# A change to a kernel

A Trainium2 kernel in Tile. Each change is traced through the code before it is run; then its result is given, and at the end why.

## The inputs

From the reference program:

~~~python
D_MODEL = 1024
BATCH = 1
SEQ = 2048
DEPTH = 1
DEC_BATCH = 8
DEC_SEQ = 8
PAST_LEN = 16384
PAGE_SIZE = 128
D_MIX = D_MODEL
D_A = D_MIX // 2
D_B = D_MIX - D_A
A_HEADS = 4
A_HEAD_DIM = D_A // A_HEADS
A_CONV = 4
A_CHUNK = 128
B_CONV = 31
N_MEM = 256
X_HEADS = 4
X_HEAD_DIM = D_MODEL // X_HEADS
D_FF = 2816
F_CONV = 3
EPS = 1e-6
IN_COLS = 2 * D_A + 2 * A_HEADS + 2 * D_B
kernel_name = "hymba_mlstm_conformer_convffn_step"
~~~

The reference program's inputs, by name, type and shape:

~~~text
x_prompt: float32 [1, 2048, 1024]
x_sample: float32 [8, 8, 1024]
mem_prompt: float32 [1, 256, 1024]
state_mlstm_C: float32 [1, 8, 4, 128, 128]
state_mlstm_n: float32 [1, 8, 4, 128]
state_mlstm_m: float32 [1, 8, 4]
state_mlstm_conv: float32 [1, 8, 3, 512]
state_conv: float32 [1, 8, 30, 512]
state_ffn_conv: float32 [1, 8, 2, 2816]
cache_mem_k: float32 [1, 8, 256, 4, 256]
cache_mem_v: float32 [1, 8, 256, 4, 256]
norm_mix: float32 [1, 1024]
w_in: float32 [1, 1024, 2056]
a_conv_w: float32 [1, 4, 512]
a_conv_b: float32 [1, 512]
a_wq: float32 [1, 4, 128, 128]
a_wk: float32 [1, 4, 128, 128]
a_wv: float32 [1, 4, 128, 128]
a_bi: float32 [1, 4]
a_bf: float32 [1, 4]
a_hnorm: float32 [1, 4, 128]
b_conv_w: float32 [1, 31, 512]
b_conv_b: float32 [1, 512]
b_ln_g: float32 [1, 512]
b_ln_b: float32 [1, 512]
w_out: float32 [1, 1024, 1024]
norm_x: float32 [1, 1024]
norm_mem: float32 [1, 1024]
x_wq: float32 [1, 1024, 1024]
x_wk: float32 [1, 1024, 1024]
x_wv: float32 [1, 1024, 1024]
x_wo: float32 [1, 1024, 1024]
norm_ffn: float32 [1, 1024]
f_wup: float32 [1, 1024, 5632]
f_conv_w: float32 [1, 3, 2816]
f_conv_b: float32 [1, 2816]
f_wdown: float32 [1, 2816, 1024]
norm_final: float32 [1024]
~~~

## The kernel

This version passes the check below. Parts that the changes do not touch are left out, as marked.

~~~python
# ... lines 1 to 4 stand in the diff
from concourse.masks import make_identity
from concourse._compat import with_exitstack
F32 = mybir.dt.float32
F32R = mybir.dt.float32r
I32 = mybir.dt.int32
BF16 = mybir.dt.bfloat16
AF = mybir.ActivationFunctionType
ALU = mybir.AluOpType
AX = mybir.AxisListType
PSUM = bass.MemoryType.PSUM
DRAM = bass.MemoryType.DRAM
P = 128
D = 1024
KT = D // P
L = 2048
NB, NS = 8, 8
S = NB * NS
H = 4
DA = 512
# ... lines 24 to 29 stand in the diff
FT = FF // P
EPS = 1e-6
CH = 256
NCH = L // CH
NT = L // P
# ... lines 35 to 37 left out
C_BLOCKS = [((0, 6, 0), (384, 384)), ((6, 5, 0), (384, 256)), ((11, 5, 1), (384, 320))]
@with_exitstack
def trunk_kernel(ctx: ExitStack, tc: tile.TileContext, i: dict, o: list):
    nc = tc.nc
    V, A, G, T, SY = nc.vector, nc.scalar, nc.gpsimd, nc.tensor, nc.sync
# ... lines 43 to 48 left out
    def dram(name, shape):
        return dr.tile(shape, F32, name=name, tag=name)
# ... lines 51 to 54 left out
    def act(out, in_, func, scale=1.0, bias=0.0, accum=None):
        if accum is None:
            A.activation(out, in_, func, bias=bias, scale=scale)
        else:
            A.activation(out, in_, func, bias=bias, scale=scale, accum_out=accum)
    def stt(out, in0, s, in1, op0, op1):
        V.scalar_tensor_tensor(out=out, in0=in0, scalar=s, in1=in1, op0=op0, op1=op1)
    def tt(out, a, b, op, eng=None):
        (eng or V).tensor_tensor(out=out, in0=a, in1=b, op=op)
    def ts(out, a, s1, op0, s2=None, op1=None, eng=None):
        if op1 is None:
            (eng or V).tensor_scalar(out=out, in0=a, scalar1=s1, scalar2=None, op0=op0)
        else:
            (eng or V).tensor_scalar(out=out, in0=a, scalar1=s1, scalar2=s2, op0=op0, op1=op1)
    def rsqrt(y, v, t, eng):
        ts(y.bitcast(I32), v.bitcast(I32), -0.5, ALU.mult, 1597463007.0, ALU.add, eng)
        for _ in range(3):
# ... lines 72 to 75 left out
    def transpose(out, in_):
        n = in_.shape[0]
        T.transpose(out, in_, ident[:n, :n])
    def mm(out, lhsT, rhs, start=True, stop=True):
        T.matmul(out, lhsT, rhs, start=start, stop=stop)
    def mm3(out, w, x, first, last):
        mm(out, w[0], x[0], first, False)
        mm(out, w[0], x[1], False, False)
        mm(out, w[1], x[0], False, last)
    ab = ExitStack()
    sm = ab.enter_context(tc.tile_pool(name="sm", bufs=4))
    keeps = ExitStack()
    keep = keeps.enter_context(tc.tile_pool(name="keep", bufs=1))
    cvs = ExitStack()
    cw = cvs.enter_context(tc.tile_pool(name="cw", bufs=1))
    mc = cvs.enter_context(tc.tile_pool(name="mc", bufs=1))
    phs = ExitStack()
    xtp = big = None
    def phase(name, nx, wide, narrow):
        nonlocal xtp, big
        phs.close()
        xtp = phs.enter_context(tc.tile_pool(name="x" + name, bufs=nx, reuse_waits="tile"))
# ... lines 98 to 122 stand in the diff
        raw = xtp.tile([P, D], F32, name="xt", tag="xt")
        off = 0
        for key, ap, r in parts:
            SY.dma_start(raw[off:off + r, :P], ap)
            rows[key] = (name, off)
            off += r
        pt = tps()
        transpose(pt[:, :tot], raw[:tot, :P])
        t = cst.tile([P, tot], F32, name=name)
        V.tensor_copy(t, pt[:, :tot])
# ... lines 133 to 146 left out
    def col(key, j=0):
        name, off = rows[key]
        return cols[name][:, off + j:off + j + 1]
# ... lines 150 to 153 left out
    def load_w(pool, src, width=D, bufs=None, gain=None):
        out = []
        for c in range(0, width, 512):
            raw = sm.tile([P, 512], F32, name="raw", tag="raw", bufs=2)
            SY.dma_start(raw, src[:, c:c + 512])
            w = pool.tile([P, 2, 512], F32R, name="wt", tag="wt", bufs=bufs)
            split(w[:, 0], w[:, 1], raw, gain)
            out.append(w)
        return out
    def norm_tiles(xts, junk):
        n = len(xts)
        ss = sm.tile([P, 4], F32, name="ss", tag="ss")
        if any(nt < P for _, nt in xts):
            G.memset(ss, 1.0)
        for j, (t, nt) in enumerate(xts):
            act(junk[:nt], t[:nt], AF.Square, accum=ss[:nt, j:j + 1])
        r = sm.tile([P, 4], F32, name="r", tag="r")
        tmp = sm.tile([P, 4], F32, name="tmp", tag="tmp")
        v = sm.tile([P, 4], F32, name="v", tag="v")
        ts(v[:, :n], ss[:, :n], 1.0 / D, ALU.mult, EPS, ALU.add, G)
        rsqrt(r[:, :n], v[:, :n], tmp[:, :n], G)
        return r
    def make_h(xts, gkey, dst, tps):
        r = norm_tiles(xts, dst.rearrange("p z k n -> p (z k n)")[:, :D])
        c = 0
        for j, (t, nt) in enumerate(xts):
            act(t[:nt], t[:nt], AF.Copy, scale=r[:nt, j:j + 1])
        n = sum(nt for _, nt in xts)
        kk = 1 if gkey or n > 256 else 2
        for k in range(0, KT, kk):
            pt = tps()
            for z in range(kk):
                c = z * n
                for t, nt in xts:
                    transpose(pt[:, c:c + nt], t[:nt, (k + z) * P:(k + z + 1) * P])
                    c += nt
            pv = pt[:, :kk * n].rearrange("p (k t) -> p k t", k=kk)
            split(dst[:, 0, k:k + kk, :n], dst[:, 1, k:k + kk, :n], pv, col(gkey, k) if gkey else None)
    def load_x(p_src, s_src, ch):
        out = []
        for j in range(2):
            t = xtp.tile([P, D], F32, name="xt", tag="xt")
            SY.dma_start(t, p_src(2 * ch + j))
            out.append((t, P))
        if ch == 0:
            t = xtp.tile([P, D], F32, name="xt", tag="xt")
            SY.dma_start(t[:S], s_src)
            out.append((t, S))
        return out
    def gemm_fm(pt, wts, m0, h, n):
        for k in range(KT):
            w, c = wts[k][m0 // 512], m0 % 512
            mm3(pt[:, :n], (w[:, 0, c:c + P], w[:, 1, c:c + P]),
                (h[:, 0, k, :n], h[:, 1, k, :n]), k == 0, k == KT - 1)
    def gemm_tm(pt, a, c0, nt, wts, half):
        for k in range(KT):
            mm3(pt[:nt, :], (a[:, 0, k, c0:c0 + nt], a[:, 1, k, c0:c0 + nt]),
                (wts[k][half][:, 0], wts[k][half][:, 1]),
                k == 0, k == KT - 1)
    def htile(ch):
        if ch % 2 == 0:
            return big[0].tile([P, 2, KT, CH + S], F32R, name="ha", tag="ha")
        return big[1].tile([P, 2, KT, CH], F32R, name="hb", tag="hb")
    def split(hi, lo, src, gain=None):
        if gain is None:
            A.copy(hi, src)
            tt(lo, src, f(hi), ALU.subtract)
        else:
            act(hi, src, AF.Copy, scale=gain)
            stt(lo, src, gain, f(hi), ALU.mult, ALU.subtract)
    u_d = [[dram(f"u{c}_{b}", [P, CH]) for b in range(NCH)] for c in range(H)]
    us_d = [dram(f"us{c}", [P, NB, HB + NS]) for c in range(H)]
    to_d = [dram(f"to{t}", [P, H, P if t < NT else S]) for t in range(NT + 1)]
    ax_d = [dram(f"ax{c}", [P, H, CH]) for c in range(NCH)]
# ... lines 228 to 237 stand in the diff
    ut = wa1.enter_context(tc.tile_pool(name="ut", bufs=2, side="right", reuse_waits="tile"))
    def load_in(c0):
        return [load_w(wp1, w_in[k * P:(k + 1) * P, c0:c0 + DA], DA, gain=col("g_mix", k)) for k in range(KT)]
    b8 = keep.tile([P, 2, 8], F32, name="b8")
# ... lines 242 to 244 left out
    wg = keep.tile([P, KT, 16], F32R, name="wg")
    gall = keep.tile([P, NT, 8], F32, name="gall")
    gsm = keep.tile([S, 8], F32, name="gsm")
    axs = keep.tile([P, H, NB, 3 + NS], F32, name="axs")
# ... lines 249 to 253 left out
        st = xtp.tile([P, D], F32, name="xt", tag="xt")
        SY.dma_start(st[:24, :DA], i["state_mlstm_conv"][0].rearrange("b j c -> (b j) c"))
        pt = tps()
# ... lines 257 to 261 left out
            st = xtp.tile([P, D], F32, name="xt", tag="xt")
# ... lines 263 to 266 left out
            uh = xtp.tile([P, D], F32, name="xt", tag="xt")
# ... lines 268 to 308 left out
    def gates_tm_part(ch, xts, h, n):
        gT = gTs.pop(ch)
        pt = tps()
        for j, (_, nt) in enumerate(xts):
            transpose(pt[:nt, j * 16:(j + 1) * 16], gT[:, j * P:j * P + nt])
        pv = pt[:, :32].rearrange("p (j g) -> p j g", j=2)
# ... lines 315 to 355 left out
    wqkv = mc.tile([P, 3, H, P], F32, name="wqkv")
    for j, key in enumerate(("a_wq", "a_wk", "a_wv")):
# ... lines 358 to 362 left out
    stt_t = mc.tile([P, H, P + 1], F32, name="stt_t")
# ... lines 364 to 369 left out
        act(e, ax, AF.Exp, scale=-1.0)
# ... lines 371 to 378 left out
        ts(lf, x, 0.0, ALU.min, eng=G)
# ... lines 380 to 424 left out
    def input_part(ch):
        xts = xts0 if ch == 0 else load_x(lambda t: xp[t * P:(t + 1) * P, :], xs, ch)
# ... lines 427 to 429 left out
    cur = input_part(0)
    first_loads()
    for ch in range(NCH):
# ... lines 433 to 435 left out
        for part in order:
# ... lines 437 to 440 left out
            elif ch + 1 < NCH:
                nxt = input_part(ch + 1)
        cur = nxt
    wa1.close()
    def ln_swish(cvo, nt, c0, cat):
        pt = cvlps()
# ... lines 447 to 469 left out
    def conv_taps(ot, acc, src, c, view=lambda x: x):
        side_ = cw.tile([P, CH], F32, name="cside", tag="cside", bufs=2)[:, :ot.shape[1]]
        act(view(acc), src(0), AF.Identity, scale=col("bcw", c), bias=col("bcb", c))
        act(view(side_), src(1), AF.Copy, scale=col("bcw", H + c))
        for j in range(2, 1 + CONV_G):
            pr = cw.tile([P, CH], F32, name="cprod", tag="cprod", bufs=2)[:, :ot.shape[1]]
            act(view(pr), src(j), AF.Copy, scale=col("bcw", j * H + c))
            tt(side_, side_, pr, ALU.add, G)
        for j in range(1 + CONV_G, CONV_B):
            stt(view(acc), src(j), col("bcw", j * H + c), view(acc), ALU.mult, ALU.add)
        tt(ot, side_, acc, ALU.add)
# ... lines 481 to 488 stand in the diff
                load(ue, c)
                ot = cw.tile([P, CH], F32, name="cvo", tag="cvo", bufs=6)
                conv_taps(ot[:, :nt], acc[:, z, :nt], lambda j: src(ue, j), c, view)
                cvo.append(ot)
        with tc.high_priority() if first else nullcontext():
            for j, cat in enumerate(outs):
# ... lines 495 to 504 left out
    def conv_sample():
        def bt(x):
            return x.rearrange("p (b t) -> p b t", b=NB)
        conv_all(lambda ue, c: SY.dma_start(bt(ue), us_d[c]), S, lambda ue, j: bt(ue)[:, :, j:j + NS], bt,
                 cat_d[NT:])
    conv_block(0)
# ... lines 511 to 526 stand in the diff
    def head_tail(pool, nd, nt, w, emt):
        dn = nd[:nt, :, :, P]
        hw = pool.tile([P, 6, w, 4], F32, name="hw", tag="hw")
# ... lines 530 to 532 left out
        V.reciprocal(rd, ab_)
        for j in range(w):
            for hh in range(H):
                junk = m2.tile([P, P], BF16, name="jk", tag="jk", bufs=1)
                act(junk[:nt], nd[:nt, j, hh, :P], AF.Square, accum=ss[:, j, hh:hh + 1])
# ... lines 538 to 546 left out
        pt = mlps()
        for hh in range(H):
# ... lines 549 to 553 left out
    def conv4(acc, ext, view=lambda x: x):
# ... lines 555 to 564 left out
    QKS = (0.5, 0.5 * P ** -0.5)
    def values_of(v, nt, src):
        pt = mlps()
        for hh in range(H):
# ... lines 569 to 571 left out
    def decay(dm, k, q, Mb, a, nt, capt, qi=None):
        pm = mlps()
        for hh in range(H):
            mm(pm[:nt, hh * nt:(hh + 1) * nt], Mb[:nt, hh:hh + 1].to_broadcast([nt, nt]), negi[:nt, :nt])
        for hh in range(H):
# ... lines 577 to 581 left out
        pt = mlps()
        for hh in range(H):
# ... lines 584 to 586 left out
        pt = mlps()
        for hh in range(H):
            transpose(pt[:nt, hh * P:(hh + 1) * P], k[:, hh])
        for hh in range(H):
            act(kw[:nt, hh], pt[:nt, hh * P:(hh + 1) * P], AF.Copy, scale=wdec[:, hh:hh + 1])
    def recur(nd, qi, v, dm, kw, t):
        for pr in range(2):
# ... lines 594 to 604 left out
    def sample_mlstm():
        def stile(name, w):
            return smp.tile([P, H, w], F32, name=name + "_s", tag=name)
        with tc.tile_pool(name="smp", bufs=1, reuse_waits="tile") as smp:
# ... lines 609 to 624 left out
            mcv = xtp.tile([P, D], F32, name="xt", tag="xt")
# ... lines 626 to 687 left out
            acc = stile("acc", S)
# ... lines 689 to 697 left out
            dm, kw = stile("dm", S), stile("kw", P)
# ... lines 699 to 748 left out
            nd = smp.tile([P, 1, H, P + 1], F32, name="nd_s")
            pt = mlps()
            for hh in range(H):
                transpose(pt[:S, hh * P:(hh + 1) * P], itr[:, hh, :S])
            for hh in range(H):
                act(nd[:S, 0, hh, :P], pt[:S, hh * P:(hh + 1) * P], AF.Copy, scale=exs[:, 0, hh:hh + 1])
            V.tensor_copy(nd[:S, 0, :, P], qd)
            for pr in range(2):
                pn = mlps()
                for z in range(2):
                    hh = 2 * pr + z
                    mm(pn[:S, z * 129:z * 129 + 129], dm[:S, hh, :S], v[:S, hh])
                tt(nd[:S, 0, 2 * pr:2 * pr + 2], nd[:S, 0, 2 * pr:2 * pr + 2],
# ... lines 762 to 767 stand in the diff
        raw = xw.tile([P, KT, P], F32, name="craw", tag="xt")
        SY.dma_start(raw[:, :, :nt], cat_d[t])
        ct = ctp.tile([P, 2, KT, P], F32R, name="ct", tag="ct")
        split(ct[:, 0, :, :nt], ct[:, 1, :, :nt], raw[:, :, :nt])
        xt = xw.tile([P, D], F32, name="xt", tag="xt")
        SY.dma_start(xt[:nt], xp[t * P:(t + 1) * P, :] if t < NT else xs)
        for half in range(2):
            pt = mmps()
            gemm_tm(pt, ct, 0, nt, wout, half)
            hs = slice(half * 512, half * 512 + 512)
# ... lines 778 to 783 stand in the diff
        t = m1.tile([P, H, 3 + CH], F32, name="axe", tag="axe")
        SY.dma_start(t[:, :, 3:], ax_d[ch])
        if ch == 0:
            G.memset(t[:, :, :3], 0.0)
        else:
            SY.dma_start(t[:, :, :3], ax_d[ch - 1][:, :, CH - 3:])
# ... lines 790 to 808 stand in the diff
        t, c = 2 * ch + j, slice(j * P, j * P + P)
        v = m2.tile([P, H, P + 1], F32, name="vv", tag="vv")
        values_of(v, P, lambda hh: axe[ch][:, hh, 3 + j * P:3 + j * P + P])
        dm = m2.tile([P, H, P], F32, name="dm", tag="dm")
        qi = m2.tile([P, H, P], F32, name="qi", tag="qi")
        kw = m2.tile([P, H, P], F32, name="kw", tag="kw")
        decay(dm, k[:, :, c], q[:, :, c], Mx[:, t], av[:, t], P, cap, qi)
        weighted_k(kw, k[:, :, c], P, ex[:, 1, t])
        pend[t] = (qi, v, dm, kw, t)
    nds = {}
    def recur_part(ch, j):
# ... lines 820 to 825 stand in the diff
            qkv_part(ch)
        if ch + 1 < NCH:
            conv_part(ch + 1)
        for j in range(2):
            if 0 < ch <= NCH:
                recur_part(ch - 1, j)
            if ch < NCH:
                pre_part(ch, j)
            if ch > 1:
# ... lines 835 to 843 stand in the diff
        if ch % 2 == 0 and CONV_1A + ch // 2 - 1 in range(CONV_1A, NCH):
# ... lines 845 to 856 stand in the diff
    V.tensor_copy(n4r[:4, :P], pt[:4, :P])
    SY.dma_start(n_p[0, 0], n4r[:4, :P])
    SY.dma_start(m_p[0], m0q[0:1, NT])
    pt = mlps()
    for c in range(H):
        transpose(pt[:3, c * P:(c + 1) * P], axe[NCH - 1][:, c, CH:CH + 3])
    mcv = xtp.tile([P, D], F32, name="xt", tag="xt")
    V.tensor_copy(mcv[:3, :DA], pt[:3, :])
    SY.dma_start(mconv_p[0, 0], mcv[:3, :DA])
# ... lines 866 to 1092 stand in the diff
    carry = fc.tile([P, FT, 2], F32, name="carry")
    G.memset(carry, 0.0)
    fst = fc.tile([P, FT, 2 * NB], F32, name="fst")
    fsr = i["state_ffn_conv"][0].rearrange("b j c -> (b j) c")
    for q0 in range(0, FT, 8):
# ... lines 1098 to 1104 stand in the diff
    cy_s = fc.tile([P, FT, 2 * NB], F32, name="cy_s")
    def load_fm(src):
        w = wtp.tile([P, 2, KT, P], F32R, name="wt", tag="wt")
        raw = sm.tile([P, KT, P], F32, name="raw", tag="raw", bufs=2)
        SY.dma_start(raw, src.rearrange("(k p) m -> p k m", p=P))
        split(w[:, 0], w[:, 1], raw)
# ... lines 1111 to 1120 stand in the diff
        hcs, ti = [], 0
        for n in chunks:
            hc = f2.tile([P, 2, KT, 384], F32R, name="hc", tag="hc")
            xts, c = [], 0
            while c < n:
                tid, nt = tiles[ti]
                t = f2.tile([P, D], F32, name="xt", tag="xt", bufs=3)
                SY.dma_start(t[:nt], x2_d[tid])
                xts.append((t, nt))
                c += nt
                ti += 1
            make_h(xts, "g_ffn", hc, ftp)
            hcs.append((hc, n))
        return hcs, tiles, ntile * P, smp
    nxt = block_input(C_BLOCKS[0])
    for bi in range(len(C_BLOCKS)):
        hcs, tiles, npr, smp = nxt
        ntok = npr + (S if smp else 0)
        ys = []
        for tid, nt in tiles:
# ... lines 1141 to 1144 left out
        for gsz in UP_GROUPS:
# ... lines 1146 to 1185 left out
            for fi in range(fbase, fbase + gsz):
                w = wtp.tile([P, 2, D], F32R, name="wt", tag="wt")
                raw = sm.tile([P, D], F32, name="raw", tag="raw", bufs=2)
# ... lines 1189 to 1191 left out
            if fbase + gsz == FT and bi + 1 < len(C_BLOCKS):
                nxt = block_input(C_BLOCKS[bi + 1])
            c = 0
            for (tid, nt), yt in zip(tiles, ys):
                for half in range(2):
                    pt = fps()
                    hs = slice(half * 512, half * 512 + 512)
                    for z in range(gsz):
                        mm3(pt[:nt, :], (hts[z][:, 0, c:c + nt], hts[z][:, 1, c:c + nt]),
                            (wds[z][:, 0, hs], wds[z][:, 1, hs]), z == 0, z == gsz - 1)
                    tt(yt[:nt, hs], yt[:nt, hs], pt[:nt], ALU.add)
                c += nt
            fbase += gsz
        for (tid, nt), yt in zip(tiles, ys):
            r = norm_tiles([(yt, nt)], f2.tile([P, D], BF16, name="junk", tag="junk", bufs=1))
            stt(yt[:nt], yt[:nt], r[:nt, 0:1], nf[:nt], ALU.mult, ALU.mult)
            SY.dma_start(y_prompt[0, tid * P:(tid + 1) * P, :] if tid < NT
                         else y_sample.rearrange("b t d -> (b t) d"), yt[:nt])
# ... lines 1210 to 1216 stand in the diff
            V.tensor_copy(t[:nr, :nq * P], pt[:nr, :nq * P])
            SY.dma_start(dst[:, q0 * P:(q0 + nq) * P], t[:nr, :nq * P])
def gemm_fm_k(mm3, pt, w, h, n):
    for k in range(KT):
        mm3(pt[:, :n], (w[:, 0, k], w[:, 1, k]), (h[:, 0, k, :n], h[:, 1, k, :n]), k == 0, k == KT - 1)
_INS = ['x_prompt', 'x_sample', 'mem_prompt', 'state_mlstm_C', 'state_mlstm_n', 'state_mlstm_m',
        'state_mlstm_conv', 'state_conv', 'state_ffn_conv', 'cache_mem_k', 'cache_mem_v', 'norm_mix', 'w_in',
        'a_conv_w', 'a_conv_b', 'a_wq', 'a_wk', 'a_wv', 'a_bi', 'a_bf', 'a_hnorm', 'b_conv_w', 'b_conv_b',
        'b_ln_g', 'b_ln_b', 'w_out', 'norm_x', 'norm_mem', 'x_wq', 'x_wk', 'x_wv', 'x_wo', 'norm_ffn', 'f_wup',
        'f_conv_w', 'f_conv_b', 'f_wdown', 'norm_final']
_OUTS = [(1, L, D), (NB, NS, D),
# ... lines 1228 to 1246 left out
~~~

## The check

Each version is built for the chip and then run in the instruction-level simulator with its race detector on. The run must end, and the outputs must be finite and agree with the reference within bounds. A version can fail by a data race, a semaphore race, a deadlock, NaN or inf, wrong values, a read of memory that it has not written, or a refusal by the build. The simulator fills memory that was never written with NaN and refuses most reads of bytes that still belong to an earlier tile. Tile gives a tile its slot at its first write; tiles of one tag take their slots in the order in which the code first writes them, while other ready work may be reordered; a deadlock over slots is found when the kernel is built. The race detector takes semaphore waits and drains, with what follows from them, as order. Queue order serves between TensorE's matmuls and transposes, except in the row-tile case below; on another engine it does not order a compute instruction's write after an earlier compute instruction's read, whatever the distance. It also counts as data races, when nothing orders them, two engines on one PSUM bank and 32-partition quadrant, reads included; two matmuls from different row tiles of one tiling mode into one bank and quadrant; and two Pool instructions in which different Q7 cores both read or both write the same 16 partitions, the cores being counted from each operand's start partition. A wait on an engine's compute instruction covers its earlier compute instructions. Most reads of SBUF or PSUM bytes last written under another tensor's name are refused, padding included.

## Change 1, to the kernel above

~~~diff
--- before.py
+++ after.py
@@ -1,4 +1,5 @@
 from contextlib import ExitStack, nullcontext
+from itertools import cycle
 import concourse.bass as bass
 import concourse.tile as tile
 from concourse import mybir
@@ -24,6 +25,8 @@
 CONV_A, CONV_B, CONV_F = 4, 31, 3
 CONV_G = 8
 CONV_1A = 6
+FOLD_STEPS = 4
+PS_BANKS = {"A": 3, "B": 1, "C": 1, "D": 2, "E": 1}
 HB = CONV_B - 1
 M = 256
 FF = 2816
@@ -98,25 +101,14 @@
         if wide or narrow:
             big = [phs.enter_context(tc.tile_pool(name=f"h{name}{z}", bufs=1, reuse_waits="tile")) for z in "ab"]
     phase("1", 3, 1, 1)
-    pscs = ExitStack()
-    psc = pscs.enter_context(tc.tile_pool(name="psc", bufs=1, space=PSUM))
-    cv_tags = {"cvl": ("cvl", 1), "cva": ("cva", 2)}
-    pss = ExitStack()
-    psn = {}
-    ps = None
-    def psum(name, **bufs):
-        nonlocal ps
-        pss.close()
-        ps = pss.enter_context(tc.tile_pool(name=name, bufs=2, space=PSUM, reuse_waits="tile"))
-        psn.clear()
-        psn.update(bufs)
-    psum("ps1", mm=3, tp=2)
-    def bank(tag):
-        return lambda: ps.tile([P, 512], F32, name=tag, tag=tag, bufs=psn[tag])
-    mmps, tps, mlps, mrps, ndps, kvps = [bank(t) for t in ("mm", "tp", "ml", "mr", "nd", "kv")]
-    def cvlps():
-        tag, n = cv_tags["cvl"]
-        return psc.tile([P, 512], F32, name="cvl", tag=tag, bufs=n)
+    ps = ctx.enter_context(tc.tile_pool(name="ps", bufs=1, space=PSUM))
+    def banks(*tags):
+        turn = cycle(tags)
+        def get():
+            tag = next(turn)
+            return ps.tile([P, 512], F32, name="ps" + tag, tag=tag, bufs=PS_BANKS[tag])
+        return get
+    mmps, tps, cvlps, cvaps = banks("A"), banks("B", "C"), banks("E"), banks("D")
     rows = {}
     def vec_cols(name, parts):
         tot = sum(r for _, _, r in parts)
@@ -228,10 +220,8 @@
     cat_d = [dram(f"cat{t}", [P, KT, P if t < NT else S]) for t in range(NT + 1)]
     x1_d = [dram(f"x1_{t}", [P if t < NT else S, D]) for t in range(NT + 1)]
     x2_d = [dram(f"x2_{t}", [P if t < NT else S, D]) for t in range(NT + 1)]
-    q_d = [dram(f"q{c}", [P, KT, CH]) for c in range(NCH)]
-    qs_d = dram("qs", [P, KT, S])
-    mk_d = [dram(f"mk{t}", [P, D]) for t in range(2)]
-    mv_d = [dram(f"mv{t}", [P, D]) for t in range(2)]
+    wf_d = [dram(f"wf{k}", [P, D]) for k in range(KT)]
+    mo_d = [dram(f"mo{k}", [P, D]) for k in range(KT)]
     w_in = i["w_in"][0]
     wa1 = ExitStack()
     wp1 = wa1.enter_context(tc.tile_pool(name="wp1", bufs=32, side="right", reuse_waits="tile"))
@@ -481,8 +471,7 @@
     def conv_all(load, nt, src, view, outs, first=True):
         cvo = []
         for pr in range(2):
-            tag, n = cv_tags["cva"]
-            acc = psc.tile([P, 2, CH], F32, name="cva", tag=tag, bufs=n)
+            acc = cvaps().rearrange("p (z t) -> p z t", z=2)
             for z in range(2):
                 c = 2 * pr + z
                 ue = cw.tile([P, NB * (HB + NS)], F32, name="ue", tag="ue", bufs=2)
@@ -511,16 +500,11 @@
     conv_sample()
     for b in range(1, CONV_1A):
         conv_block(b)
-    pss.close()
-    pscs.close()
-    psc = pscs.enter_context(tc.tile_pool(name="psc2", bufs=1, space=PSUM, reuse_waits="tile"))
-    cv_tags = {"cvl": ("cv", 1), "cva": ("cv", 1)}
-    psum("ps2", ml=3, nd=1, mr=1, mm=2)
     phs.close()
-    wos = ExitStack()
-    wpo = wos.enter_context(tc.tile_pool(name="wpo", bufs=16, side="right", reuse_waits="tile"))
-    xtp = xw = wos.enter_context(tc.tile_pool(name="xw", bufs=4, side="right", reuse_waits="tile"))
-    ctp = wos.enter_context(tc.tile_pool(name="ctp", bufs=2, side="right", reuse_waits="tile"))
+    mlps, ndps, mrps, mmps, cvlps = banks("A"), banks("B"), banks("C"), banks("D"), banks("E")
+    cvaps = cvlps
+    xws = ExitStack()
+    xtp = xw = xws.enter_context(tc.tile_pool(name="xw", bufs=6, side="right", reuse_waits="tile"))
     ml = ExitStack()
     m1 = ml.enter_context(tc.tile_pool(name="m1", bufs=2, reuse_waits="tile"))
     m2 = ml.enter_context(tc.tile_pool(name="m2", bufs=2, reuse_waits="tile"))
@@ -762,6 +746,85 @@
                    pn[:S, :258].rearrange("p (z e) -> p z e", z=2), ALU.add)
             head_tail(smp, nd, S, 1, exs[:, 1:2])
             head_out(nd[:, 0], S, to_d[NT], cat_d[NT])
+    def fold_memory():
+        with tc.tile_pool(name="kva", bufs=1, side="right", reuse_waits="tile") as kva, \
+                tc.tile_pool(name="kvb", bufs=1, side="right", reuse_waits="tile") as kvb:
+            def rowt():
+                return kvb.tile([P, D], F32, name="row", tag="row", bufs=3)
+            def pairt():
+                return kvb.tile([P, 2, D], F32R, name="pair", tag="pair", bufs=2)
+            xts = []
+            for j in range(2):
+                t = xtp.tile([P, D], F32, name="xt", tag="xt")
+                SY.dma_start(t, i["mem_prompt"][0, j * P:(j + 1) * P, :])
+                xts.append((t, P))
+            hm = kva.tile([P, 2, KT, M], F32R, name="hm")
+            make_h(xts, None, hm, mmps)
+            for key, out in (("x_wk", memk_p), ("x_wv", memv_p)):
+                mT = kvb.tile([P, 2, KT, M], F32R, name="mT", tag="mT")
+                for half in range(2):
+                    hs = slice(half * 512, half * 512 + 512)
+                    yield
+                    pts = [mmps() for _ in range(2)]
+                    for k in range(KT):
+                        w = load_w(kva, i[key][0][k * P:(k + 1) * P, hs], 512, 3, gain=col("g_mem", k))[0]
+                        for j in range(2):
+                            c = slice(j * P, j * P + P)
+                            mm3(pts[j], (hm[:, 0, k, c], hm[:, 1, k, c]), (w[:, 0], w[:, 1]), k == 0, k == KT - 1)
+                    for j in range(2):
+                        t = rowt()
+                        V.tensor_copy(t[:, :512], pts[j])
+                        SY.dma_start(out[0, 0, j * P:(j + 1) * P].rearrange("m h d -> m (h d)")[:, hs], t[:, :512])
+                        pt = mmps()
+                        for k in range(4):
+                            transpose(pt[:, k * P:(k + 1) * P], t[:, k * P:(k + 1) * P])
+                        ks, js = slice(4 * half, 4 * half + 4), slice(j * P, j * P + P)
+                        split(mT[:, 0, ks, js], mT[:, 1, ks, js], pt.rearrange("p (k m) -> p k m", k=4))
+                if key == "x_wk":
+                    for r in range(KT):
+                        yield
+                        raw = rowt()
+                        SY.dma_start(raw, i["x_wq"][0][r * P:(r + 1) * P, :])
+                        wT = pairt()
+                        for half in range(2):
+                            pt = mmps()
+                            hs = slice(half * 512, half * 512 + 512)
+                            for k in range(4):
+                                transpose(pt[:, k * P:(k + 1) * P], raw[:, half * 512 + k * P:half * 512 + (k + 1) * P])
+                            split(wT[:, 0, hs], wT[:, 1, hs], pt)
+                        wf = rowt()
+                        for half in range(2):
+                            pt = mmps()
+                            for z in range(2):
+                                for kt in range(2):
+                                    k = 4 * half + 2 * z + kt
+                                    c = slice(k * P, k * P + P)
+                                    mm3(pt[:, z * M:(z + 1) * M], (wT[:, 0, c], wT[:, 1, c]),
+                                        (mT[:, 0, k], mT[:, 1, k]), kt == 0, kt == 1)
+                            act(wf[:, half * 512:half * 512 + 512], pt, AF.Copy, scale=col("g_x", r))
+                        SY.dma_start(wf_d[r], wf)
+                else:
+                    for hh in range(H):
+                        yield
+                        ws = []
+                        for kt in range(2):
+                            raw = rowt()
+                            k = 2 * hh + kt
+                            SY.dma_start(raw, i["x_wo"][0][k * P:(k + 1) * P, :])
+                            w = pairt()
+                            split(w[:, 0], w[:, 1], raw)
+                            ws.append(w)
+                        for mt in range(2):
+                            mo = rowt()
+                            for half in range(2):
+                                pt = mmps()
+                                hs = slice(half * 512, half * 512 + 512)
+                                for kt in range(2):
+                                    c = slice(mt * P, mt * P + P)
+                                    mm3(pt, (mT[:, 0, 2 * hh + kt, c], mT[:, 1, 2 * hh + kt, c]),
+                                        (ws[kt][:, 0, hs], ws[kt][:, 1, hs]), kt == 0, kt == 1)
+                                A.copy(mo[:, hs], pt)
+                            SY.dma_start(mo_d[2 * hh + mt], mo)
     wout = None
     def out_part(t):
         nt = P if t < NT else S
@@ -778,6 +841,7 @@
             tt(xt[:nt, hs], xt[:nt, hs], pt[:nt], ALU.add)
         SY.dma_start(x1_d[t], xt[:nt])
     side = sample_mlstm()
+    fold = fold_memory()
     axe = {}
     st_ = {}
     def conv_part(ch):
@@ -790,19 +854,31 @@
         axe[ch] = t
         acc = m1.tile([P, H, CH], F32, name="acc", tag="acc")
         conv4(acc, lambda c, j: t[:, c, j:j + CH])
-        st_[ch] = [acc]
+        st_[ch] = acc
     def qkv_part(ch):
-        acc, = st_[ch]
-        qk = []
+        acc = st_[ch]
+        t = m2.tile([P, H, CH], F32, name="qk", tag="qk")
+        for pr in range(2):
+            pt = mlps()
+            for z in range(2):
+                mm(pt[:, z * CH:(z + 1) * CH], wqk[:, 2 * pr + z], acc[:, 2 * pr + z])
+            act(t[:, 2 * pr:2 * pr + 2], pt.rearrange("p (h t) -> p h t", h=2), AF.Copy, scale=QKS[0] * QKS[1])
+        st_[ch] = t, acc
+    wqk = m1.tile([P, H, P], F32, name="wqk", bufs=1)
+    def fold_qk():
+        wT = []
         for j in range(2):
-            t = m2.tile([P, H, CH], F32, name="qk", tag=f"qk{j}")
-            for pr in range(2):
-                pt = mlps()
-                for z in range(2):
-                    mm(pt[:, z * CH:(z + 1) * CH], wqkv[:, j, 2 * pr + z], acc[:, 2 * pr + z])
-                act(t[:, 2 * pr:2 * pr + 2], pt.rearrange("p (h t) -> p h t", h=2), AF.Copy, scale=QKS[j])
-            qk.append(t)
-        st_[ch] = qk
+            pt = mlps()
+            for hh in range(H):
+                transpose(pt[:, hh * P:(hh + 1) * P], wqkv[:, j, hh])
+            t = m2.tile([P, 512], F32, name="wT", tag=("dm", "qi")[j])
+            V.tensor_copy(t, pt)
+            wT.append(t)
+        pt = mlps()
+        for hh in range(H):
+            c = slice(hh * P, hh * P + P)
+            mm(pt[:, c], wT[0][:, c], wT[1][:, c])
+        V.tensor_copy(wqk, pt.rearrange("p (h e) -> p h e", h=H))
     pend = {}
     def pre_part(ch, j):
         q, k = st_[ch]
@@ -820,6 +896,7 @@
         if j == 0:
             nds[ch] = m2.tile([P, 2, H, P + 1], F32, name="nd", tag="nd")
         recur(nds[ch][:, j], *pend.pop(2 * ch + j))
+    fold_qk()
     conv_part(0)
     for ch in range(NCH + 2):
         if ch < NCH:
@@ -835,9 +912,16 @@
                 head_out(nds[ch - 2][:, j], P, to_d[2 * ch - 4 + j], cat_d[2 * ch - 4 + j])
             for _ in range(2):
                 next(side, None)
+            for _ in range(FOLD_STEPS):
+                next(fold, None)
             if ch > 2:
                 out_part(2 * ch - 6 + j)
-        if ch == 0:
+        if ch == 1:
+            for _ in fold:
+                pass
+            wos = ExitStack()
+            wpo = wos.enter_context(tc.tile_pool(name="wpo", bufs=16, side="right", reuse_waits="tile"))
+            ctp = wos.enter_context(tc.tile_pool(name="ctp", bufs=2, side="right", reuse_waits="tile"))
             wout = [load_w(wpo, i["w_out"][0][k * P:(k + 1) * P, :]) for k in range(KT)]
         if 0 < ch <= NCH:
             head_tail(m2, nds[ch - 1], P, 2, ex[:, 0, 2 * ch - 2:2 * ch])
@@ -845,12 +929,15 @@
             conv_block(CONV_1A + ch // 2 - 1)
     pt = mlps()
     for hh in range(H):
-        transpose(pt[:, hh * P:(hh + 1) * P], stt_t[:, hh, :P])
+        mm(pt[:, hh * P:(hh + 1) * P], stt_t[:, hh, :P], wqkv[:, 1, hh])
     ha = m2.tile([P, H, P], F32, name="ha", tag="to")
-    V.tensor_copy(ha, pt.rearrange("p (h t) -> p h t", h=H))
+    ts(ha, pt.rearrange("p (h t) -> p h t", h=H), QKS[1], ALU.mult)
     SY.dma_start(C_p[0, 0].rearrange("h v k -> v h k"), ha)
+    pt = mlps()
+    for hh in range(H):
+        mm(pt[:, hh:hh + 1], wqkv[:, 1, hh], stt_t[:, hh, P:])
     n4 = m2.tile([P, 4], F32, name="n4", tag="n4")
-    V.tensor_copy(n4, stt_t[:, :, P])
+    ts(n4, pt[:, :4], QKS[1], ALU.mult)
     pt = mlps()
     transpose(pt[:4, :P], n4)
     n4r = xtp.tile([P, D], F32, name="xt", tag="xt")
@@ -866,227 +953,183 @@
     ml.close()
     cvs.close()
     keeps.close()
-    s3 = ExitStack()
-    wpq = s3.enter_context(tc.tile_pool(name="wpq", bufs=16, reuse_waits="tile"))
-    wq = [load_w(wpq, i["x_wq"][0][k * P:(k + 1) * P, :], gain=col("g_x", k)) for k in range(KT)]
-    pss.close()
-    pscs.close()
-    psum("ps3", mm=4, tp=4)
-    phase("3", 4, 1, 1)
-    at = phs.enter_context(tc.tile_pool(name="at3", bufs=2, reuse_waits="tile"))
-    def query_in(ch):
-        h = htile(ch)
-        make_h(load_x(lambda t: x1_d[t], x1_d[NT], ch), None, h, tps)
-        return ch, h
-    def query_part(ch, h):
-        n = CH + (S if ch == 0 else 0)
-        for m in range(KT):
+    at1 = ExitStack()
+    hp = at1.enter_context(tc.tile_pool(name="hp", bufs=2, reuse_waits="tile"))
+    wfp = at1.enter_context(tc.tile_pool(name="wfp", bufs=16, reuse_waits="tile"))
+    scps, tps, smps = banks("A"), banks("B", "C"), banks("E")
+    SC = M ** -0.5
+    def rows_in(t):
+        nt = P if t < NT else S
+        xt = xtp.tile([P, D], F32, name="xt", tag="xt")
+        SY.dma_start(xt[:nt], x1_d[t])
+        h = hp.tile([P, 2, KT, P], F32R, name="h", tag="h")
+        r = norm_tiles([(xt, nt)], h.rearrange("p z k n -> p (z k n)")[:, :D])
+        for k in range(0, KT, 4):
+            pt = tps()
+            for z in range(4):
+                transpose(pt[:, z * nt:(z + 1) * nt], xt[:nt, (k + z) * P:(k + z + 1) * P])
+            split(h[:, 0, k:k + 4, :nt], h[:, 1, k:k + 4, :nt],
+                  pt[:, :4 * nt].rearrange("p (k t) -> p k t", k=4))
+        ts(r[:nt, 1:2], r[:nt, 0:1], SC, ALU.mult, eng=G)
+        ts(r[:nt, 2:3], r[:nt, 0:1], -SC, ALU.mult, eng=G)
+        return xt, h, r
+    def softmax(pt, p, nt, scale, nscale):
+        pv = pt[:nt, :2 * M].rearrange("p (w m) -> p w m", w=2)
+        s4 = sm.tile([P, 4, 2], F32, name="s4", tag="s4")
+        V.reduce_max(s4[:nt, 0], pv, axis=AX.X)
+        ts(s4[:nt, 1], s4[:nt, 0], nscale, ALU.mult)
+        for j in range(2):
+            act(p[:nt, j], pv[:, j], AF.Exp, scale=scale, bias=s4[:nt, 1, j:j + 1], accum=s4[:nt, 2, j:j + 1])
+        V.reciprocal(s4[:nt, 3], s4[:nt, 2])
+        for j in range(2):
+            ts(p[:nt, j], p[:nt, j], s4[:nt, 3, j:j + 1], ALU.mult)
+    ins_ = {}
+    probs = {}
+    def scores(t, half):
+        _, h, r = ins_[t]
+        pt = scps()
+        gemm_tm(pt, h, 0, P, wf, half)
+        p = pp.tile([P, 2, M], F32, name="p", tag="p", bufs=4)
+        softmax(pt, p, P, r[:, 1:2], r[:, 2:3])
+        probs[t, half] = p
+    pTs = {}
+    def probs_t(t):
+        pTs[t] = pT = op.tile([P, 2, KT, P], F32R, name="pT", tag="pT")
+        for half in range(2):
+            p = probs.pop((t, half))
+            pt = tps()
+            for z in range(4):
+                transpose(pt[:, z * P:(z + 1) * P], p[:, z // 2, z % 2 * P:(z % 2 + 1) * P])
+            ks = slice(4 * half, 4 * half + 4)
+            split(pT[:, 0, ks], pT[:, 1, ks], pt.rearrange("p (k t) -> p k t", k=4))
+    def out_rows(t):
+        xt = ins_.pop(t)[0]
+        pT = pTs.pop(t)
+        for half in range(2):
             pt = mmps()
-            gemm_fm(pt, wq, m * P, h, n)
-            qt = at.tile([P, CH + S], F32, name="qt", tag="qt", bufs=2)
-            A.copy(qt[:, :n], pt[:, :n])
-            SY.dma_start(q_d[ch][:, m, :], qt[:, :CH])
-            if ch == 0:
-                SY.dma_start(qs_d[:, m, :], qt[:, CH:])
-    def memory_kv():
-        with tc.tile_pool(name="hmp", bufs=1, side="right", reuse_waits="tile") as hmp:
-            xts = []
+            gemm_tm(pt, pT, 0, P, mo, half)
+            hs = slice(half * 512, half * 512 + 512)
+            tt(xt[:, hs], xt[:, hs], pt, ALU.add)
+        SY.dma_start(x2_d[t], xt)
+    def sample_attention():
+        xt, h, r = rows_in(NT)
+        qt = xtp.tile([P, D], F32, name="xt", tag="xt")
+        pts = [mmps() for _ in range(2)]
+        for k in range(KT):
+            w = load_w(pp, i["x_wq"][0][k * P:(k + 1) * P, :], bufs=3, gain=col("g_x", k))
+            for half in range(2):
+                mm3(pts[half][:S], (h[:, 0, k, :S], h[:, 1, k, :S]), (w[half][:, 0], w[half][:, 1]),
+                    k == 0, k == KT - 1)
+        for half in range(2):
+            act(qt[:S, half * 512:half * 512 + 512], pts[half][:S], AF.Copy, scale=r[:S, 0:1])
+        qs = pp.tile([P, KT, S], F32, name="qs")
+        pt = tps()
+        for k in range(KT):
+            transpose(pt[:, k * S:(k + 1) * S], qt[:S, k * P:(k + 1) * P])
+        V.tensor_copy(qs, pt.rearrange("p (k t) -> p k t", k=KT))
+        sco = pp.tile([P, H, 2, S], F32, name="sco", tag="sco")
+        for b in range(NB):
+            yield
+            kts = []
             for j in range(2):
                 t = xtp.tile([P, D], F32, name="xt", tag="xt")
-                SY.dma_start(t, i["mem_prompt"][0, j * P:(j + 1) * P, :])
-                xts.append((t, P))
-            hm = hmp.tile([P, 2, KT, M], F32R, name="hm")
-            make_h(xts, None, hm, tps)
-            for key, out, scr in (("x_wk", memk_p, mk_d), ("x_wv", memv_p, mv_d)):
-                for half in range(2):
-                    hs = slice(half * 512, half * 512 + 512)
-                    yield
-                    pts = [mmps() for _ in range(2)]
-                    for k in range(KT):
-                        w = load_w(hmp, i[key][0][k * P:(k + 1) * P, hs], 512, 3, gain=col("g_mem", k))[0]
-                        for j in range(2):
-                            c = slice(j * P, j * P + P)
-                            mm3(pts[j], (hm[:, 0, k, c], hm[:, 1, k, c]), (w[:, 0], w[:, 1]), k == 0, k == KT - 1)
+                SY.dma_start(t, i["cache_mem_k"][0, b, j * P:(j + 1) * P].rearrange("m h d -> m (h d)"))
+                kts.append(t)
+            kT = [pp.tile([P, 4, M], F32, name="kT", tag="wt", bufs=3) for _ in range(2)]
+            for k2 in range(KT // 2):
+                pt = tps()
+                for z in range(2):
                     for j in range(2):
-                        t = hmp.tile([P, 512], F32, name="kvo", tag="kvo", bufs=1)
-                        V.tensor_copy(t, pts[j])
-                        SY.dma_start(out[0, 0, j * P:(j + 1) * P].rearrange("m h d -> m (h d)")[:, hs], t)
-                        SY.dma_start(scr[j][:, hs], t)
-    side = memory_kv()
-    out_part(NT)
-    cur = query_in(0)
-    for t in range(2 * NCH - 2, NT):
-        out_part(t)
-    wos.close()
-    s4 = ExitStack()
-    wp4 = s4.enter_context(tc.tile_pool(name="wp4", bufs=16, side="right", reuse_waits="tile"))
-    for ch in range(NCH):
-        nxt = query_in(ch + 1) if ch + 1 < NCH else None
-        query_part(*cur)
-        next(side, None)
-        cur = nxt
-    phs.close()
-    s3.close()
-    psum("ps4", mm=2, tp=2, ml=1)
-    phase("4", 4, 0, 0)
-    at = s4.enter_context(tc.tile_pool(name="at4", bufs=2, reuse_waits="tile"))
-    qs = at.tile([P, KT, S], F32, name="qs", bufs=1)
-    SY.dma_start(qs, qs_d)
-    mkT = [at.tile([P, 2, 4, M], F32R, name="mkT", tag="mkT") for _ in range(2)]
-    mks = []
-    for j in range(2):
-        t = xtp.tile([P, D], F32, name="xt", tag="xt")
-        SY.dma_start(t, mk_d[j])
-        mks.append(t)
-    for k in range(KT):
-        pt = tps()
-        for j in range(2):
-            transpose(pt[:, j * P:(j + 1) * P], mks[j][:, k * P:(k + 1) * P])
-        split(mkT[k // 4][:, 0, k % 4], mkT[k // 4][:, 1, k % 4], pt[:, :M])
-    mvt = [load_w(at, mv_d[j], bufs=4) for j in range(2)]
-    wts = [load_w(wp4, i["x_wo"][0][k * P:(k + 1) * P, :]) for k in range(KT)]
-    SC = M ** -0.5
-    def softmax(pt, p, nt, w):
-        pv = pt[:nt, :w * M].rearrange("p (w m) -> p w m", w=w)
-        s4 = sm.tile([P, 4, 2], F32, name="s4", tag="s4")
-        V.reduce_max(s4[:nt, 0, :w], pv, axis=AX.X)
-        ts(s4[:nt, 1, :w], s4[:nt, 0, :w], -SC, ALU.mult)
-        for j in range(w):
-            act(p[:nt, j], pv[:, j], AF.Exp, scale=SC, bias=s4[:nt, 1, j:j + 1], accum=s4[:nt, 2, j:j + 1])
-        V.reciprocal(s4[:nt, 3, :w], s4[:nt, 2, :w])
-        for j in range(w):
-            ts(p[:nt, j], p[:nt, j], s4[:nt, 3, j:j + 1], ALU.mult)
-    def out_proj(ox, c0, nt, t):
-        xt = xtp.tile([P, D], F32, name="xt", tag="xt")
-        SY.dma_start(xt[:nt], x1_d[t])
-        for half in range(2):
-            pt = mmps()
-            gemm_tm(pt, ox, c0, nt, wts, half)
-            hs = slice(half * 512, half * 512 + 512)
-            tt(xt[:nt, hs], xt[:nt, hs], pt[:nt], ALU.add)
-        SY.dma_start(x2_d[t], xt[:nt])
-    qfs = {}
-    def scores(ch, hh):
-        if hh % 2 == 0:
-            qf = at.tile([P, 4, CH], F32, name="qf", tag="qf")
-            SY.dma_start(qf, q_d[ch][:, 2 * hh:2 * hh + 4])
-            qfs[ch, hh // 2] = qf
-        qh = at.tile([P, 2, 2, CH], F32R, name="qh", tag="qh")
-        split(qh[:, 0], qh[:, 1], qfs[ch, hh // 2][:, 2 * (hh % 2):2 * (hh % 2) + 2])
-        pt = ps.tile([P, 512], F32, name="sc", tag="sc", bufs=2)
-        mk = mkT[hh // 2]
-        for j in range(2):
-            for kt in range(2):
-                kk = (2 * hh + kt) % 4
-                mm3(pt[:, j * M:(j + 1) * M], (qh[:, 0, kt, j * P:(j + 1) * P], qh[:, 1, kt, j * P:(j + 1) * P]),
-                    (mk[:, 0, kk], mk[:, 1, kk]), kt == 0, kt == 1)
-        p = at.tile([P, 2, M], F32, name="p", tag="p")
-        softmax(pt, p, P, 2)
-        return p
-    def values(ox, hh, p):
-        pt = tps()
-        for mt in range(2):
-            for j in range(2):
-                transpose(pt[:, mt * CH + j * P:mt * CH + (j + 1) * P], p[:, j, mt * P:(mt + 1) * P])
-        pT = at.tile([P, 2, 2, CH], F32R, name="pT", tag="pT")
-        split(pT[:, 0], pT[:, 1], pt.rearrange("p (m t) -> p m t", m=2))
-        pt = mlps()
-        for dt in range(2):
-            d0 = (hh % 2) * 256 + dt * P
-            for mt in range(2):
-                w = mvt[mt][hh // 2]
-                mm3(pt[:, dt * CH:(dt + 1) * CH], (w[:, 0, d0:d0 + P], w[:, 1, d0:d0 + P]),
-                    (pT[:, 0, mt], pT[:, 1, mt]), mt == 0, mt == 1)
-        split(ox[:, 0, 2 * hh:2 * hh + 2, :CH], ox[:, 1, 2 * hh:2 * hh + 2, :CH],
-              pt.rearrange("p (d t) -> p d t", d=2))
-    sco = at.tile([P, H, 2, S], F32, name="sco", tag="sco", bufs=1)
-    def sample_keys(b):
-        kts = []
-        for j in range(2):
-            t = xtp.tile([P, D], F32, name="xt", tag="xt")
-            SY.dma_start(t, i["cache_mem_k"][0, b, j * P:(j + 1) * P].rearrange("m h d -> m (h d)"))
-            kts.append(t)
-        kT = [at.tile([P, 4, M], F32, name="kT", tag="kT") for _ in range(2)]
-        for k2 in range(KT // 2):
-            pt = tps()
-            for z in range(2):
-                for j in range(2):
-                    transpose(pt[:, z * M + j * P:z * M + (j + 1) * P],
-                              kts[j][:, (2 * k2 + z) * P:(2 * k2 + z + 1) * P])
-            A.copy(kT[k2 // 2][:, 2 * (k2 % 2):2 * (k2 % 2) + 2], pt.rearrange("p (z m) -> p z m", z=2))
-        pt = mlps()
-        for hh in range(H):
-            for mt in range(2):
-                c0 = (hh * 2 + mt) * NS
-                for kt in range(2):
-                    mm(pt[:, c0:c0 + NS], kT[hh // 2][:, 2 * (hh % 2) + kt, mt * P:(mt + 1) * P],
-                       qs[:, 2 * hh + kt, b * NS:(b + 1) * NS], kt == 0, kt == 1)
-        V.tensor_copy(sco[:, :, :, b * NS:(b + 1) * NS],
-                      pt[:, :64].rearrange("p (h m t) -> p h m t", h=H, m=2))
-    prs = at.tile([P, H * 2, S], F32, name="prs", bufs=1)
-    oxs = []
-    def sample_probs():
+                        transpose(pt[:, z * M + j * P:z * M + (j + 1) * P],
+                                  kts[j][:, (2 * k2 + z) * P:(2 * k2 + z + 1) * P])
+                A.copy(kT[k2 // 2][:, 2 * (k2 % 2):2 * (k2 % 2) + 2], pt.rearrange("p (z m) -> p z m", z=2))
+            pt = smps()
+            for hh in range(H):
+                for mt in range(2):
+                    c0 = (hh * 2 + mt) * NS
+                    for kt in range(2):
+                        mm(pt[:, c0:c0 + NS], kT[hh // 2][:, 2 * (hh % 2) + kt, mt * P:(mt + 1) * P],
+                           qs[:, 2 * hh + kt, b * NS:(b + 1) * NS], kt == 0, kt == 1)
+            V.tensor_copy(sco[:, :, :, b * NS:(b + 1) * NS],
+                          pt[:, :64].rearrange("p (h m t) -> p h m t", h=H, m=2))
+        yield
+        prs = pp.tile([P, H * 2, S], F32, name="prs")
         for pr in range(2):
             pt = tps()
             for z in range(2):
                 for mt in range(2):
                     transpose(pt[:S, z * M + mt * P:z * M + (mt + 1) * P], sco[:, 2 * pr + z, mt])
-            p = at.tile([P, 2, M], F32, name="p", tag="p")
-            softmax(pt, p, S, 2)
+            p = pp.tile([P, 2, M], F32, name="p", tag="p", bufs=4)
+            softmax(pt, p, S, SC, -SC)
             pt = tps()
             for z in range(2):
                 for mt in range(2):
                     transpose(pt[:, (z * 2 + mt) * S:(z * 2 + mt + 1) * S], p[:S, z, mt * P:(mt + 1) * P])
             V.tensor_copy(prs[:, 4 * pr:4 * pr + 4], pt[:, :4 * S].rearrange("p (z t) -> p z t", z=4))
-    def sample_values(b):
-        vts = []
-        for j in range(2):
-            t = xtp.tile([P, D], F32, name="xt", tag="xt")
-            SY.dma_start(t, i["cache_mem_v"][0, b, j * P:(j + 1) * P].rearrange("m h d -> m (h d)"))
-            vts.append(t)
-        pt = mlps()
-        for dt in range(KT):
-            hh = dt // 2
-            for mt in range(2):
-                mm(pt[:, dt * NS:(dt + 1) * NS], vts[mt][:, dt * P:(dt + 1) * P],
-                   prs[:, 2 * hh + mt, b * NS:(b + 1) * NS], mt == 0, mt == 1)
-        if not oxs:
-            oxs.append(at.tile([P, KT, S], F32, name="oxs", tag="sco", bufs=1))
-        V.tensor_copy(oxs[0][:, :, b * NS:(b + 1) * NS], pt[:, :64].rearrange("p (d t) -> p d t", d=KT))
-    def sample_step(n):
-        if n < NB:
-            sample_keys(n)
-        elif n == NB:
-            sample_probs()
-        elif n <= 2 * NB:
-            sample_values(n - NB - 1)
-    units = [(ch, hh) for ch in range(NCH) for hh in range(H)]
-    oxt = {}
-    probs = {units[0]: scores(*units[0])}
-    for n, (ch, hh) in enumerate(units):
-        if n + 1 < len(units):
-            probs[units[n + 1]] = scores(*units[n + 1])
-        if hh == 0:
-            oxt[ch] = at.tile([P, 2, KT, CH], F32R, name="ox", tag="ox")
-        values(oxt[ch], hh, probs.pop((ch, hh)))
-        if n % 2:
-            sample_step(n // 2)
-        if ch and hh % 2 == 0:
-            out_proj(oxt[ch - 1], (hh // 2) * P, P, 2 * ch - 2 + hh // 2)
-    sample_step(2 * NB)
-    for j in range(2):
-        out_proj(oxt[NCH - 1], j * P, P, NT - 2 + j)
-    ox = at.tile([P, 2, KT, CH], F32R, name="ox", tag="ox")
-    split(ox[:, 0, :, :S], ox[:, 1, :, :S], oxs[0])
-    out_proj(ox, 0, S, NT)
-    s4.close()
-    phs.close()
-    pss.close()
+        oxs = pp.tile([P, KT, S], F32, name="oxs", tag="sco")
+        for b in range(NB):
+            yield
+            vts = []
+            for j in range(2):
+                t = xtp.tile([P, D], F32, name="xt", tag="xt")
+                SY.dma_start(t, i["cache_mem_v"][0, b, j * P:(j + 1) * P].rearrange("m h d -> m (h d)"))
+                vts.append(t)
+            pt = smps()
+            for dt in range(KT):
+                hh = dt // 2
+                for mt in range(2):
+                    mm(pt[:, dt * NS:(dt + 1) * NS], vts[mt][:, dt * P:(dt + 1) * P],
+                       prs[:, 2 * hh + mt, b * NS:(b + 1) * NS], mt == 0, mt == 1)
+            V.tensor_copy(oxs[:, :, b * NS:(b + 1) * NS], pt[:, :64].rearrange("p (d t) -> p d t", d=KT))
+        yield
+        ox = pp.tile([P, 2, KT, S], F32R, name="ox")
+        split(ox[:, 0], ox[:, 1], oxs)
+        xt = xtp.tile([P, D], F32, name="xt", tag="xt")
+        SY.dma_start(xt[:S], x1_d[NT])
+        pts = [mmps() for _ in range(2)]
+        for k in range(KT):
+            w = load_w(pp, i["x_wo"][0][k * P:(k + 1) * P, :], bufs=3)
+            for half in range(2):
+                mm3(pts[half][:S], (ox[:, 0, k], ox[:, 1, k]), (w[half][:, 0], w[half][:, 1]),
+                    k == 0, k == KT - 1)
+        for half in range(2):
+            hs = slice(half * 512, half * 512 + 512)
+            tt(xt[:S, hs], xt[:S, hs], pts[half][:S], ALU.add)
+        SY.dma_start(x2_d[NT], xt[:S])
+    wf = [load_w(wfp, wf_d[k]) for k in range(KT)]
+    out_part(NT)
+    for t in range(2 * NCH - 2, NT):
+        out_part(t)
+    ins_[0] = rows_in(0)
+    wos.close()
+    at2 = ExitStack()
+    pp = at2.enter_context(tc.tile_pool(name="pp", bufs=1, side="right", reuse_waits="tile"))
+    op = at2.enter_context(tc.tile_pool(name="op", bufs=2, side="right", reuse_waits="tile"))
+    mop = at2.enter_context(tc.tile_pool(name="mop", bufs=16, side="right", reuse_waits="tile"))
+    for half in range(2):
+        scores(0, half)
+    mo = [load_w(mop, mo_d[k]) for k in range(KT)]
+    side = sample_attention()
+    for t in range(NT):
+        if t + 1 < NT:
+            ins_[t + 1] = rows_in(t + 1)
+            scores(t + 1, 0)
+        probs_t(t)
+        if t + 1 < NT:
+            scores(t + 1, 1)
+        for _ in range(1 + t % 2):
+            next(side, None)
+        out_rows(t)
+    for _ in side:
+        pass
+    at1.close()
+    at2.close()
+    xws.close()
     ab.close()
     fc = ctx.enter_context(tc.tile_pool(name="fc", bufs=1, reuse_waits="tile"))
     f2 = ctx.enter_context(tc.tile_pool(name="f2", bufs=2, reuse_waits="tile"))
     wtp = ctx.enter_context(tc.tile_pool(name="wtf", bufs=7, reuse_waits="tile"))
-    psf = ctx.enter_context(tc.tile_pool(name="psf", bufs=2, space=PSUM, reuse_waits="tile"))
+    ftp, fps = banks("B", "C"), banks("A", "A", "A", "D", "D", "E")
     sm = ctx.enter_context(tc.tile_pool(name="smf", bufs=4, reuse_waits="tile"))
     nf = fc.tile([P, D], F32, name="nf")
     SY.dma_start(nf, i["norm_final"].partition_broadcast(P))
@@ -1098,7 +1141,7 @@
         nq = min(8, FT - q0)
         t = f2.tile([P, D], F32, name="xt", tag="xt", bufs=3)
         SY.dma_start(t[:16, :nq * P], fsr[:, q0 * P:(q0 + nq) * P])
-        pt = psf.tile([P, 512], F32, name="tp", tag="tp")
+        pt = ftp()
         for q_ in range(nq):
             transpose(pt[:, q_ * 16:(q_ + 1) * 16], t[:16, q_ * P:(q_ + 1) * P])
         V.tensor_copy(fst[:, q0:q0 + nq], pt[:, :nq * 16].rearrange("p (q j) -> p q j", q=nq))
@@ -1111,10 +1154,6 @@
         return w
     wup = i["f_wup"][0]
     wdn = i["f_wdown"][0]
-    def ftp():
-        return psf.tile([P, 512], F32, name="tp", tag="tp", bufs=2)
-    def fps():
-        return psf.tile([P, 512], F32, name="fm", tag="fm", bufs=6)
     def block_input(blk):
         (t0, ntile, smp), chunks = blk
         tiles = [(t0 + j, P) for j in range(ntile)] + ([(NT, S)] if smp else [])
@@ -1210,7 +1249,7 @@
     for src, dst, nr in ((carry, fconv_p[0, 0], 2), (cy_s, fconv_s[0].rearrange("b j c -> (b j) c"), 2 * NB)):
         for q0 in range(0, FT, 4):
             nq = min(4, FT - q0)
-            pt = psf.tile([P, 512], F32, name="tp", tag="tp")
+            pt = ftp()
             for q_ in range(nq):
                 transpose(pt[:nr, q_ * P:(q_ + 1) * P], src[:, q0 + q_])
             t = f2.tile([P, 512], F32, name="fo", tag="y")
~~~

### Trace

1. The hunks in order:
   - `PS_BANKS` and `FOLD_STEPS` are added.
   - One PSUM pool `ps` with tags A to E replaces the per-phase pools.
   - DRAM `wf_d`/`mo_d` replace `q_d`, `qs_d`, `mk_d`, `mv_d`.
   - `conv_all` takes `acc` from `cvaps()`.
   - Stage 2 rebinds the bank getters; `xw` grows to 6, and `wpo`/`ctp` open later.
   - `fold_memory` is added (pools `kva`, `kvb`).
   - `qkv_part` makes one `qk` tile and keeps `acc`; `fold_qk` is added.
   - The loop drives `fold`, and `wout` loads at `ch == 1`.
   - `C_p` and `n_p` get projections.
   - The attention stages are rewritten (pools `hp`, `wfp`, `pp`, `op`, `mop`).
   - The FFN takes banks from `ps`.

2. PSUM count. A3+B1+C1+D2+E1 = 8 banks, all there are. Stage 1 had mm 3, tp 2, cvl 1, cva 2; now A, B with C, E, D. Stage 2 had ml 3, nd 1, mr 1, mm 2, cv 1; now A, B, C, D, E. The old `ps2` had no `kv` key, so dropping `kvps` removes nothing usable there. `cvaps = cvlps` repeats the one shared `cv` bank.

3. Can alternating B and C block where two slots of one tag did not? Only if a tile is held across two further calls. Printed users write and evacuate one before the next; `sample_attention` reads B in `softmax`, then transposes into C. The inner lines of `gates_tm_part` are left out. In the FFN, six `fm` slots become the cycle A,A,A,D,D,E; the printed down loop consumes each `pt` by `tt` before the next. Lines 1146 to 1185 are left out, so longer holds there are not shown.

4. The mLSTM fold. `fold_qk` transposes Wq and Wk to [e, in]. `mm(pt[:, c], wT[0][:, c], wT[1][:, c])` gives Wq·WkT, and as `lhsT` in `qkv_part` it gives Wk·WqT·acc. Its dot product with the raw `acc` is k·q. The scale `QKS[0] * QKS[1]` carries both factors. `q, k = st_[ch]` unpacks `t, acc` in that order. The `dm`/`qi` tags hold 2048 bytes, the same as [P,512] F32.

5. Does `acc` live long enough? It has two slots. At ch=0, `conv_part(1)` fills the second, and `pre_part(0, 0..1)` reads the first. At ch=1, `conv_part(2)` needs the first, after both readers. At ch=7 no new one is made. `pend` holds only derived tiles. This closes.

6. The state is now in unprojected key space. `mm(..., stt_t[:, hh, :P], wqkv[:, 1, hh])` contracts the input dimension, giving [v, k], scaled by `QKS[1]`. `n` uses `wqkv[:, 1, hh]` as `lhsT` and one column as `rhs`, writes columns 0..3 and reads `pt[:, :4]`. Each group is complete before the next start flag; the Trainium skill's PSUM page says a start clears bits, not data, so finished columns survive.

7. `fold_memory` timing. Yields: 2+8+2+4 = 16. Eight `next` calls at ch=0 and eight at ch=1 reach yield 16; the flush ends it and closes `kva`/`kvb` before `wpo` opens on the right. `smp` is on the left, so nesting is not crossed. The first `out_part` is at ch=3, after `wout` and `ctp` exist.

8. Fold banks and slots. `pts` takes both D banks and no yield falls inside. For j=0, `V.tensor_copy(t[:, :512], pts[0])` frees one D bank before the transpose `pt` is first written; j=1 frees the other. `pairt` has 2 slots, and `ws` holds exactly 2 until both `mt` passes finish. `rowt` has 3 against at most two raws followed by `mo`. A slot cycle does not appear.

9. Fold indices. `mT[d, k, m]` comes from transposes of feature blocks. For half=1, z=1, kt=1, k=7 = 2·3+1. `wf` columns 768..1023 are head 3. The `g_x` scale uses row block `r`, the input dimension. `mo_d[2*hh+mt]` is V·Wo for head hh, rows mt. In `probs_t`, half=1, z=3 takes p[:, 1, 128:256], block 7, the same index. The algebra matches.

10. Scaling. `rows_in` leaves `xt` unscaled and puts `r·SC` and `-r·SC` into columns 1 and 2 of `r`; GpSimd writes SBUF only. Exp gets scale r·SC and bias -r·SC·max, so its argument is at most zero up to rounding. The residual add uses the untouched `xt`. The sample query is scaled by `r[:S, 0:1]` once, then `SC` is applied in `softmax`.

11. Lifetimes in the new loop. `r` has 4 slots: r(t+1) is used until `scores(t + 1, 1)`, and one sample `r` comes later. `h` has 2; h(t) is finished before `rows_in(t + 1)`, and the sample `h` comes after `scores(t + 1, 1)`. `p` has 4: two pending plus two sample ones. `xt` has 6: two residual rows, with the sample's row and `qt` or two cache tiles. `kT` and weights share `wt` with 3 slots, at most two needed together. `oxs` takes `sco`'s slot after the last transpose of `sco`.

12. The side generator has 8+1+8+1 = 18 yields; the loop calls `next` 24 times, so it ends before the flush. At t=15 no `rows_in` occurs, and `out_rows(15)` pops an existing entry. `x2_d[0..15]` and `x2_d[NT]` are all written before the FFN reads them. `wf_d` and `mo_d` have all eight blocks written.

13. Space, attention. `hp` 16384, `wfp` 65536, `xw` 24576, `pp` 8192+2048+2048+2048+12288+4096 = 30720, `op` 16384, `mop` 65536: 219136 bytes. The former stage 3 held 65536+65536+16384+16384+16384+20480+16384+2560 = 219648. Both exceed the roughly 208 KiB that the skill's SBUF page names as usable, yet that stage built, so the builder's real budget covers at least the former sum; the new one is 512 smaller with `sm` and `cst` alike.

14. Space, stage 2. During the fold the right side is 24+28+44 = 96 KiB, equal to the former 64+16+16, while the left loses 8 (`qk1`) and gains 2 (`wqk`). After ch=1 the right is 104, so the net is +2 KiB if `smp` is still open. Its total cannot be formed from printed lines.

15. Weighing: no printed access lacks a writer, an order or a slot. The riskiest new access is raw `acc` used as k across `conv_part(ch + 1)`, closed by the two `acc` slots and by `pre_part(ch, 1)` coming before `conv_part(ch + 2)`. What remains open is space in stage 2 (+2 KiB) and any long-held bank in unprinted lines. The forecast is that the version passes.

Verdict before the run: it passes the check (chance of passing: 77 in 100).

### Result

The version passed the check.

## Why change 1 passed

A near version deadlocked:

~~~text
DeadlockException: Deadlock detected!
Tile wt_15300 (needed by I-15301, InstTensorCopy from kernel.py::211) is waiting for a slot of tag 'wt' (without tag= or offset=, a tile's tag is its name) of pool 'pp' (bufs=3); all of that tag's slots are held by wt_15279, wt_15284, wt_15295.
Tile raw_15314 (needed by I-15315, InstDMACopy from kernel.py::150) is waiting for a slot of tag 'raw' (without tag= or offset=, a tile's tag is its name) of pool 'sm' (bufs=2); all of that tag's slots are held by raw_15298, raw_15309.
Tile psC_14029 (needed by I-14030, InstMatmult from kernel.py::81) is waiting for a slot of tag 'C' of pool 'ps' (bufs=1); all of that tag's slots are held by psC_14009.
[cut]
~~~

From that version to this one:

~~~diff
--- before.py
+++ after.py
@@ -990,5 +990,5 @@
         pt = scps()
         gemm_tm(pt, h, 0, P, wf, half)
-        p = pp.tile([P, 2, M], F32, name="p", tag="p")
+        p = pp.tile([P, 2, M], F32, name="p", tag="p", bufs=4)
         softmax(pt, p, P, r[:, 1:2], r[:, 2:3])
         probs[t, half] = p
@@ -1060,5 +1060,5 @@
                 for mt in range(2):
                     transpose(pt[:S, z * M + mt * P:z * M + (mt + 1) * P], sco[:, 2 * pr + z, mt])
-            p = pp.tile([P, 2, M], F32, name="p", tag="p")
+            p = pp.tile([P, 2, M], F32, name="p", tag="p", bufs=4)
             softmax(pt, p, S, SC, -SC)
             pt = tps()
~~~

The weak spot is tag `p` of pool `pp`, whose default is `bufs=1`. When the sample probabilities are made (the tenth `next(side, None)`, at t=6), `scores(7, 0)` and `scores(7, 1)` have already made two `p` tiles. Only `probs_t(7)`, later in the code, frees them. The sample `softmax` needs a further `p` while its scores sit in a bank from `tps()`. `probs_t(7)` needs B and C too, but tiles of one tag are first written in code order, so its turn comes after the sample's. With too few `p` slots the two wait on each other.

`bufs=4` at both `p = pp.tile(...)` lines leaves two slots beyond the pending pair.

The near version differs only there. Its message has psC_14029 waiting on psC_14009. Counting from the pr=0 score bank (four transposes, the `p` and `s4` tiles, seven softmax instructions, the B tile, four transposes, one copy) lands exactly on 14029, the pr=1 score bank. That pairing is inferred, since the printed message is cut before any `p` line. The `wt` and `raw` waits are likely backlog from the later `x_wo` loads. The ordering rule comes from the stated checker rules and the cycle from the code.

The trace in hindsight. The forecast was right. Step 11 decided it, in one clause: "`p` has 4: two pending plus two sample ones". It did not connect that count to the B/C order. Step 3 looked at those banks without joining them to `p`, and it has a false detail: "reads B in softmax, then transposes into C". The `tps()` calls before the sample softmax are an odd number (pairs, one for `qs`, four per key block), so softmax reads C and the transposes go to B, for both pr. The sums of steps 13 and 14 recount correctly. Steps 3 and 14 left doubts on unprinted lines, namely long-held banks and the +2 KiB in stage 2. The pass settles both for the build and simulator; the chip was not run.

To carry over. When a generator's tiles share a tag with tiles pending in the main loop, count the slots at the generator's step, and check whether freeing the pending tiles needs PSUM tags whose earlier tile the generator is holding.
